# A change to a kernel

A Trainium2 kernel in raw Bass. Each change is traced through the code before it is run; then its result is given, and at the end why.

## The inputs

From the reference program:

~~~python
D_MODEL = 1024
BATCH = 1
SEQ = 256
DEPTH = 1
PLE_DIM = 256
DIFF_HEADS = 4
DIFF_HEAD_DIM = 64
DIFF_WIDTH = DIFF_HEADS * 2 * DIFF_HEAD_DIM
MOBA_HEADS = 8
MOBA_HEAD_DIM = 64
MOBA_WIDTH = MOBA_HEADS * MOBA_HEAD_DIM
MOBA_BLOCK = 256
MOBA_TOPK = 3
ROT_DIM = 16
ROPE_THETA = 500000.0
Q_CHUNK = 128
N_BRANCHES = 2
IN_COLS = 4 * DIFF_WIDTH + 4 * MOBA_WIDTH + N_BRANCHES * D_MODEL
EPS = 1e-6
SUBLN_EPS = 1e-5
D_MIX = D_MODEL
HEAD_DIM = 64
NSA_HEADS = 8
NSA_KV_HEADS = 2
NSA_WIDTH = NSA_HEADS * HEAD_DIM
KV_W = NSA_KV_HEADS * HEAD_DIM
CONV_GROUPS = 8
CONV_WIDTH = D_MIX - NSA_WIDTH
CONV_K = 3
CMP_BLK = 32
CMP_STRIDE = 16
SEL_BLK = 64
SEL_TOPN = 8
WINDOW = 512
Q_BLK = 64
FORCE_SCORE = 1e4
REL_BUCKETS = 32
REL_MAX_DIST = 128
PEER_HEADS = 8
PEER_NKEYS = 128
PEER_EXPERTS = PEER_NKEYS * PEER_NKEYS
PEER_QDIM = 128
PEER_TOPK = 16
PEER_CHUNK = 128
IN_COLS_2 = sum(IN_SIZES)
SPLIT_POINTS = tuple(int(v) for v in np.cumsum(IN_SIZES)[:-1])
def setup_inputs(seed=0):
    out = dict(first_inputs(seed))
    for name, value in second_inputs(seed + 1).items():
        if name != "x":
            out[name + "_2"] = value
    return out
def setup_inputs(seed=0):
    import zlib
    import numpy as np
    out = dict(_drawn_inputs(seed))
    spreads = {}
    factors = {'norm_g': 4.678,
     'lambda_k1': 6.171,
     'lambda_q2': 6.301,
     'lambda_k2': 2.765,
     'subln_g': 8.0,
     'ln_ffn_g_2': 4.019,
     'cmp_pe_k_2': 8.0,
     'cmp_pe_v_2': 3.416,
     'norm_attn_g_2': 4.507,
     'norm_conv_g_2': 4.831}
    for name, (base, spread) in spreads.items():
        noise = np.random.default_rng([zlib.crc32(name.encode()), seed]).standard_normal(out[name].shape)
        drawn = base * np.exp(spread * noise) if base else spread * noise
        out[name] = __import__('jax').numpy.asarray(drawn.astype(out[name].dtype))
    for name, factor in factors.items():
        out[name] = (out[name] * factor).astype(out[name].dtype)
    return out
~~~

## The kernel

This version passes the check below. Parts that the changes do not touch are left out, as marked.

~~~python
from contextlib import ExitStack
import numpy as np
import concourse.bass as bass
from concourse import mybir
F32 = mybir.dt.float32
F32R = mybir.dt.float32r
BF16 = mybir.dt.bfloat16
U32 = mybir.dt.uint32
ALU = mybir.AluOpType
ACT = mybir.ActivationFunctionType
AX = mybir.AxisListType.X
P = 128
T = 256
TT = T // P
D = 1024
KC = D // P
DH = 64
HEADS = 8
# ... lines 19 to 24 left out
EPS, SUBLN_EPS = 1e-6, 1e-5
# ... lines 26 to 34 left out
RING = 4
HSLOT = D // 2
TRI = P + T
# ... lines 38 to 41 left out
FIRST2 = [f"nq{b}" for b in range(4)] + ["kc", "vc", "ks", "kw", "nv", "gt"]
SLOTS_OF = {"dv": 4, "mv": 4, "nv": 2}
ROWS = {"dv": (4, 512, T), "mv": (4, 512, T), "nv": (2, T, T)}
def plan():
    steps = [("norm", 0), ("small",)]
    fill, mod = list(FILL1), list(range(24))
# ... lines 48 to 52 left out
    for p in range(8):
# ... lines 54 to 58 left out
        steps += [("proj", fill.pop(0))]
        steps.append(("pv", p))
# ... lines 61 to 68 stand in the diff
    steps += [("soft", 8), ("proj", fill.pop(0)), ("cmpt",)]
# ... lines 70 to 91 left out
STEPS, SLOTS = plan()
NSLOT = len(SLOTS)
SLOT_AT = {}
for _n, (_s, _i) in enumerate(SLOTS):
    SLOT_AT.setdefault(_s, _n)
SPLIT = {_n: _k for _k, _n in enumerate(n for n, (s, _) in enumerate(SLOTS) if s[0] not in ("ple", "cmpk", "cmpv"))}
NSPLIT = len(SPLIT)
SLOT_OF_SPLIT = {_k: _n for _n, _k in SPLIT.items()}
POOL_TILES = 48
QUADS = T // 4
COPY_LAG = 4
# ... lines 103 to 105 left out
PAR = {}
# ... lines 107 to 110 left out
    PAR[_name] = (_at, _at + _w)
    _at += _w
NPAR = _at
# ... lines 114 to 120 left out
def block_program(nc, x_t, p_t, params, consts, weights, c_rows, mods, w2k, w2v, pe, keys, u_t, v_rows, final_rows,
                  bias_dram, g_dram, out_t):
    with ExitStack() as ctx:
        def sb(name, shape, dt=F32):
            return ctx.enter_context(nc.sbuf_tensor(name, shape, dt))
        def sem(name):
            return ctx.enter_context(nc.semaphore(name))
        psum = ctx.enter_context(nc.psum_tensor("psum", [P, 8, 512], F32))
        arena = sb("arena", [P, P, T])
        ring = sb("ring", [P, RING, D])
        xres = sb("xres", [P, KC, T])
        w_hi = sb("w_hi", [P, 4, HSLOT], F32R)
        w_lo = sb("w_lo", [P, 4, HSLOT], F32R)
        h_hi = sb("h_hi", [P, KC, T], F32R)
        h_lo = sb("h_lo", [P, KC, T], F32R)
        s_sb = sb("s_sb", [P, TT * 2 * HEADS * NKEYS])
        par = sb("par", [P, NPAR])
        ident = sb("ident", [P, P])
        iota = sb("iota", [P, P])
        ones = sb("ones", [P, P])
        valid = sb("valid", [P, TT])
        mod = sb("mod", [P, 48])
        gm = sb("gm", [P, 2, KC])
        std = sb("std", [P, T])
        rstd = sb("rstd", [P, T])
        small = sb("small", [P, 64])
        nmax = sb("nmax", [P, 2, 4])
        sums = sb("sums", [P, 2, 4])
        rsum = sb("rsum", [P, 2, 4])
        gsig = sb("gsig", [P, TT, 24])
# ... lines 151 to 157 stand in the diff
            return arena[:, a, :] if n == 1 else arena[:, a:a + n, :]
        def flat(a, n):
            return arena[:, a:a + n, :].rearrange("p a b -> p (a b)")
        QK, RAW, DV, MV, SIL, SIG, OT = 0, 16, 32, 36, 40, 48, 64
        SC, PT, EX, SQ, MERGED, PLE, PTOK, TAB, MSK, REL = 72, 78, 88, 94, 102, 110, 118, 120, 122, 124
        SHEET, NQ, KS, KW, KCW, VCW, NV, CONV = 0, 16, 20, 21, 22, 25, 28, 30
        CSC, CPT, CBIAS, BD, H1, PROD = 42, 44, 46, 48, 50, 52
        QP = 112
# ... lines 166 to 172 stand in the diff
        best_v = blk(106).rearrange("p (i h k) -> p i h k", i=TT, h=HEADS)
# ... lines 174 to 179 left out
        rel_c = flat(REL, 4)[:, 0:TRI + 512]
# ... lines 181 to 192 left out
        def sc_of(p):
            return flat(SC + 3 * (p % 2), 3).rearrange("p (m c) -> p m c", m=2)
        def ex_of(p):
# ... lines 196 to 202 stand in the diff
        def cmp_of(k):
            return flat(P - 16 + 8 * k, 8).rearrange("p (h k a) -> p h k a", h=HEADS, k=TOPK)
# ... lines 205 to 229 left out
        def abuf(n):
            return psum[:, n % 2, 0:T]
# ... lines 232 to 238 left out
        sheet_in = sem("sheet_in")
# ... lines 240 to 246 left out
        rel_read = sem("rel_read")
        rel_done = sem("rel_done")
        a_done = sem("a_done")
        a_read = sem("a_read")
        v_done = sem("v_done")
        v_read = sem("v_read")
        mod_in = [sem(f"mod_in{i}") for i in range(2)]
        mod_done = sem("mod_done")
        mod_ready = sem("mod_ready")
# ... lines 256 to 259 left out
        half_used = sem("half_used")
        t_ready = sem("t_ready")
        th_done = sem("th_done")
        part_hi = sem("part_hi")
# ... lines 264 to 271 stand in the diff
        sin_done = sem("sin_done")
# ... lines 273 to 287 left out
        o_ready = sem("o_ready")
        x_ready = sem("x_ready")
# ... lines 290 to 334 left out
        a_order, v_order = [], []
# ... lines 336 to 342 stand in the diff
                a_order += [s + (j,) for j in range(TT)]
# ... lines 344 to 357 left out
            elif k == "mix":
                a_order += [s]
            if k == "merge":
# ... lines 361 to 373 stand in the diff
            return {"merge": (blk(OT + c), (sub_done, 3 * c + 3) if c < 4 else (o_ready, c - 3),
                              (a_done, filled("proj", "gb7"))),
# ... lines 376 to 415 left out
        first_2 = SPLIT[SLOT_AT[("proj", "nq0")]]
        WIDE = ("merge", "out1", "gate", "out2", "wq")
        def ahead(s):
            if s[0] == "soft":
                later = [x for x in STEPS[STEPS.index(s):] if x[0] == "proj"]
                return ahead(later[0]) if later else -1
            if s == ("scores", 9):
                return SPLIT[SLOT_AT[("proj", "cb0")]]
            if s == ("proj", "gt"):
                return SPLIT[SLOT_AT[s]]
# ... lines 426 to 437 stand in the diff
            def load_slot(n):
# ... lines 439 to 454 left out
            sp.dma_start(rel_c[0:33, :], consts[0:33, CST["rev"][0]:CST["fwd"][1]]).then_inc(small_in, 16)
            sp.dma_start(blk(PTOK, 2), p_t).then_inc(small_in, 16)
            sp.dma_start(c_act, c_rows).then_inc(small_in, 16)
            for n in range(2, RING):
# ... lines 459 to 465 stand in the diff
                    for w in range(2):
                        sp.dma_start(win_of(w)[:, 2, :], pe[w]).then_inc(cmp_in, 16)
                load_slot(n)
            def load_tile(src, base, s, n, waits):
# ... lines 470 to 505 left out
        def _(pe_):
# ... lines 507 to 510 left out
            def take_a(n):
                if n >= 2:
                    pe_.wait_ge(a_read, n - 1)
                return abuf(n)
            def take_v(n):
                if n >= 4:
                    pe_.wait_ge(v_read, n - 3)
                return vbuf(n)
            def mm(out, lhs, rhs, start, stop, **kw):
                return nc.tensor.matmul(out, lhs, rhs, start=start, stop=stop, **kw)
            def sum_squares(n, sq, chunks, ready):
                out = take_a(n)
                for c in range(chunks):
                    ready(c)
# ... lines 525 to 539 stand in the diff
                for c in range(chunks):
                    ready(c)
                    last = mm(out, w[:, width + c * P:width + c * P + P], rhs[:, c, :], c == 0, c == chunks - 1)
                last.then_inc(done, 1)
            def split_mms(out, half, at, rhs, first, last):
                w1, w0 = w_hi[:, half, at:at + P], w_lo[:, half, at:at + P]
                mm(out, w1, rhs[0], first, False)
                mm(out, w1, rhs[1], False, False)
                return mm(out, w0, rhs[0], False, last)
            def half_ready(k, b, low=None):
                pe_.wait_ge(hi_done, 2 * k + b + 1)
                who, value = low or ((lo0_done, lo1_done)[b], k + 1)
                pe_.wait_ge(who, value)
                return (2 * k + b) % 4
            def split_projection(n, k, ready, take=take_a, done=a_done):
                out = take(n)
                for b in range(2):
                    half = half_ready(k, b)
                    for c4 in range(4):
                        c = 4 * b + c4
# ... lines 560 to 565 stand in the diff
                pe_.wait_ge(a_read, filled("proj", rope_blocks[b]))
                out = take_v(VT[("rope", rope_blocks[b])])
                mm(out, perm, blk(RAW + b), True, True).then_inc(v_done, 1)
            pending = []
            for s in STEPS:
                kind = s[0]
# ... lines 572 to 598 stand in the diff
                    jobs, width, cols = ROWS[s[1]]
                    k0, slots = SPLIT[SLOT_AT[s]], SLOTS_OF.get(s[1], 1)
                    take, at, done = (take_v, VT, v_done) if jobs == 4 else (take_a, AT, a_done)
                    pe_.wait_ge(h_ready, 8 if jobs == 4 else 16)
                    out = [take(at[s + (j,)]) for j in range(jobs)]
                    each = HSLOT // width
                    for x in range(2 * slots):
                        half = half_ready(k0 + x // 2, x % 2)
                        for j in range(jobs):
# ... lines 608 to 616 left out
                            if x == 2 * slots - 1:
                                last.then_inc(done, 1)
                        if x < 2 * slots - 1:
# ... lines 620 to 626 stand in the diff
                            rope_turn(pending.pop(0))
                elif kind == "gates":
                    pe_.wait_ge(a_read, filled("proj", "gt"))
# ... lines 630 to 633 left out
                elif kind == "scores":
# ... lines 635 to 637 left out
                    if p < 8:
                        pe_.wait_ge(rope_done, 16)
                        pe_.wait_ge(v_read, VT[("proj", "mv", 3)] + 1)
                        base = QK if p < 4 else QK + 8
                        b = p % 4
# ... lines 643 to 649 stand in the diff
                    out = scb(p)
# ... lines 651 to 655 left out
                elif kind == "turn":
                    p = s[1]
                    pe_.wait_ge(probs_done, p + 1)
# ... lines 659 to 665 stand in the diff
                                                       ex_of(p)[:, m, c * P:c * P + P], ident[:, :])
# ... lines 667 to 717 left out
                elif kind in ("out1", "out2"):
                    for nb in range(KC):
                        split_projection(VT[s + (nb,)], SPLIT[SLOT_AT[s]] + nb, part_ready(kind), take_v, v_done)
                        if kind == "out2" and nb >= 2:
                            add_square(3, nb - 2)
                elif kind == "gate":
# ... lines 724 to 730 stand in the diff
                    pe_.wait_ge(a_read, filled("proj", ("kc", "vc")[which]))
# ... lines 732 to 738 left out
                elif kind in ("cmpk1", "cmpv1"):
# ... lines 740 to 751 left out
                    last.then_inc(a_done, 1)
# ... lines 753 to 758 stand in the diff
                                at = (i * 4 + r) * CMP_PAD
                                last = mm(psum[:, 6 + g, at:at + CMP_PAD], blk(NQ + r)[DH * g:DH * g + DH, P * i:P * i + P],
# ... lines 761 to 883 left out
        def _(act):
# ... lines 885 to 888 left out
            def square(src, dst, done):
                nc.scalar.activation(dst, src, ACT.Square).then_inc(done, 1)
# ... lines 891 to 920 left out
            def high_parts(kind, chunks):
                for c in chunks:
                    src, made, free = part_of(kind, c)
                    act.wait_ge(*made)
                    act.wait_ge(*free)
# ... lines 926 to 938 stand in the diff
                    for b in range(2):
# ... lines 940 to 942 left out
            for s in STEPS:
# ... lines 944 to 948 left out
                if kind in WIDE:
                    for j in range(KC):
# ... lines 951 to 953 left out
                        if kind == "gate":
                            act.wait_ge(v_read, VT[("merge", 2 * j + 1)] + 1)
                            empty(AT[s + (j,)], blk(SIG + j), ACT.Sigmoid)
# ... lines 957 to 963 stand in the diff
                    nc.scalar.activation(small[:, 2:4], small[:, 0:2], ACT.Exp).then_inc(cact_ready, 1)
                    nc.scalar.activation(c_act, c_act, ACT.Silu).then_inc(cact_ready, 1)
                elif kind == "norm":
                    k = s[1]
# ... lines 968 to 996 stand in the diff
                    act.wait_ge(a_done, AT[s] + 1)
                    nc.scalar.activation(gsig[:, :, :], abuf(AT[s]).rearrange("p (i n) -> p i n", i=TT)[:, :, 0:24],
# ... lines 999 to 1002 left out
                elif kind == "proj" and s[1] in ("kc", "vc"):
                    act.wait_ge(a_done, AT[s] + 1)
                    win = win_of(0 if s[1] == "kc" else 1)
                    for g in range(2):
                        src = abuf(AT[s])[DH * g:DH * g + DH, :]
# ... lines 1008 to 1040 left out
                elif kind == "pv":
                    p = s[1]
                    empty(AT[s], blk(OT + (p if p < 8 else 4 + (p - 9) // 2)))
                    if p < 4:
                        act.wait_ge(a_read, filled("pv", p))
                        act.wait_ge(a_done, filled("norm", 0, "ssq"))
# ... lines 1047 to 1053 stand in the diff
                        n = AT[s + (j,)]
                        act.wait_ge(a_done, n + 1)
                        nc.scalar.activation(flat(SQ + 2 * j, 2), psum[:, n % 2, :], ACT.Sqrt, scale=1.0 / P,
                                             bias=eps_c[:, 1:2]).then_inc(a_read, 1)
# ... lines 1058 to 1085 left out
                elif kind == "mix":
                    if s[1] == 0:
                        act.wait_ge(a_done, filled("gates"))
                        for b in range(4):
                            act.wait_ge(conv_done, b + 1)
# ... lines 1091 to 1097 stand in the diff
                elif kind == "route":
                    for n in range(2):
                        high_u(n, n, True)
                    for x in range(4):
                        i, first = x // 2, 4 * (x % 2)
# ... lines 1103 to 1192 left out
            for n in range(28, 48):
                high_v(n % 4, n, False)
                high_act(n % 4, n, None, False)
                if n < 32:
# ... lines 1197 to 1199 left out
                    nc.scalar.activation(x_rows[:, k // 2, half_of(k % 2)], psum[:, XBANKS[k], :], ACT.Copy).then_inc(xt_read, 1)
                if n in (40, 41):
                    b = n - 40
# ... lines 1203 to 1209 stand in the diff
                                     accum_out=small[:, 16 + k:17 + k]).then_inc(row_squared, 1)
# ... lines 1211 to 1214 left out
        def _(pool):
            def low(k, half, src, hi_value, done):
                pool.wait_ge(hi_done, hi_value)
                nc.gpsimd.tensor_tensor(w_lo[:, half, :], src, w_hi[:, half, :].bitcast(F32), ALU.subtract)\
                    .then_inc(done, 1)
            def load_mod(m):
                if m >= 2:
                    pool.wait_ge(mod_done, m - 1)
                pool.dma_start(flat(MODR[24 <= m < 40] + 4 * (m % 2), 4), mods[m]).then_inc(mod_in[m % 2], 16)
            k_lo = 0
            for s in STEPS:
                kind = s[0]
                while k_lo <= ahead(s):
                    src = ring[:, SLOT_OF_SPLIT[k_lo] % RING, HSLOT:D]
                    low(k_lo, (2 * k_lo + 1) % 4, src, 2 * k_lo + 2, lo1_done)
                    k_lo += 1
                if kind in WIDE:
                    for j in range(KC):
                        while k_lo <= ahead_in(s, j):
                            src = ring[:, SLOT_OF_SPLIT[k_lo] % RING, HSLOT:D]
# ... lines 1235 to 1238 left out
                            load_mod(m)
# ... lines 1240 to 1255 stand in the diff
                    skew = bass.AP(bias_dram.tensor, bias_dram.offset + P - 1,
                                   [[HEADS * TRI - 1, P], [TRI, HEADS], [1, T]])
                    pool.dma_start(sheet, skew).then_inc(sheet_in, 16)
                elif kind == "ple":
                    pool.wait_ge(a_done, filled("pv", 7))
                    load_mod(24)
                    load_mod(25)
                elif kind == "proj" and s[1] in rope_blocks:
                    b = rope_blocks.index(s[1])
# ... lines 1265 to 1270 stand in the diff
                        pool.wait_ge(inv_done, p + 1)
                    else:
                        pool.wait_ge(gated_done, p - 7)
                    for m in range(2):
                        for i in range(TT):
                            cols = slice(0, P) if i == 0 else slice(P, TRI)
                            n = 2 * m + i
# ... lines 1278 to 1285 stand in the diff
                        pool.wait_ge(a_read, filled("proj", f"ch{b}"))
                        nc.gpsimd.tensor_tensor(blk(CONV + 4 + b), blk(CONV + 4 + b), blk(CONV + 8 + b), ALU.mult)\
# ... lines 1288 to 1316 left out
        def _(dve):
# ... lines 1318 to 1320 left out
            def inverse(std_value, ready):
                dve.wait_ge(a_read, std_value)
                v.reciprocal(rstd[:, :], std[:, :]).then_inc(rstd_ready, 1)
                dve.wait_ge(rstd_ready, ready)
# ... lines 1325 to 1328 left out
            def modulation(m):
                dve.wait_ge(mod_in[m % 2], 16 * (m // 2 + 1))
                dve.wait_ge(cact_ready, 2)
                if m:
                    dve.wait_ge(mod_done, m)
                v.tensor_tensor_reduce(junk, flat(MODR[24 <= m < 40] + 4 * (m % 2), 4), c_act, 1.0, pcol("b_mod", m),
                                       ALU.mult, ALU.add, mod[:, m:m + 1]).then_inc(mod_done, 1)
            def rope(b):
# ... lines 1337 to 1339 left out
                v.tensor_tensor(tmp, vbuf(n), sin_t, ALU.mult).then_inc(v_read, 1)
                dve.wait_ge(v_read, n + 1)
                dve.wait_ge(cos_done, b + 1)
# ... lines 1343 to 1348 stand in the diff
                while k_lo <= last:
                    low(2 * k_lo % 4, ring[:, SLOT_OF_SPLIT[k_lo] % RING, 0:HSLOT], 2 * k_lo + 1)
                    k_lo += 1
# ... lines 1352 to 1357 left out
            for s in STEPS:
# ... lines 1359 to 1365 left out
                if kind == "small":
# ... lines 1367 to 1372 left out
                    v.tensor_tensor(small[:, 4:5], small[:, 3:4], small[:, 2:3], ALU.subtract).then_inc(lam_step, 1)
                    dve.wait_ge(lam_step, 3)
                    v.tensor_scalar(small[:, 5:6], small[:, 4:5], -LAM_INIT, None, ALU.add).then_inc(lam_step, 1)
# ... lines 1376 to 1442 stand in the diff
                    lows(NSPLIT - 1)
# ... lines 1444 to 1453 left out
                elif kind == "scores":
                    p = s[1]
# ... lines 1456 to 1461 stand in the diff
                        v.scalar_tensor_tensor(sc, scb(p), SCALE, m3, ALU.mult, ALU.add).then_inc(masked_done, 1)
                    else:
                        if p == 8:
                            dve.wait_ge(sheet_in, 32)
                        j = (p - 8) // 2
                        bias = sheet[:, j:j + 5:4, :]
# ... lines 1468 to 1529 left out
                elif kind == "out1":
                    for nb in range(KC):
                        lows(ahead_in(s, nb))
                        n = VT[s + (nb,)]
                        dve.wait_ge(v_done, n + 1)
# ... lines 1535 to 1540 stand in the diff
                        v.tensor_tensor(blk(PLE + nb), blk(PLE + nb), blk(SIG + nb), ALU.mult).then_inc(ple_step, 1)
                        dve.wait_ge(ple_step, nb + 1)
                        v.tensor_tensor(blk(MERGED + nb), xres[:, nb, :], blk(PLE + nb), ALU.add).then_inc(x_ready, 1)
                        if nb < KC - 1:
                            modulation(32 + nb)
                elif kind == "cmps":
# ... lines 1547 to 1550 left out
                    for g in range(2):
                        src = psum[:, 6 + g, 0:T].rearrange("p (i c) -> p i c", i=TT)
# ... lines 1553 to 1587 left out
                elif kind == "mix":
                    j = s[1]
# ... lines 1590 to 1596 stand in the diff
                        v.scalar_tensor_tensor(o, o, g, rstd[:, :], ALU.mult, ALU.mult).then_inc(o_ready, 1)
# ... lines 1598 to 1793 left out
    for base in (0, DH):
# ... lines 1795 to 1818 left out
    at = np.cumsum([0, 512, 128, 128, 128, 128, 128, 128, 24, 512, 512, 512])
# ... lines 1820 to 1854 left out
        elif k in ("cmpk", "cmpv"):
# ... lines 1856 to 1868 left out
    par = np.zeros((P, NPAR), np.float32)
    rel = np.ones((33, 8), np.float32)
# ... lines 1871 to 1900 left out
    bias_dram = nc.dram_tensor("bias_rows", (P, HEADS, TRI), F32, kind="Internal").ap()
# ... lines 1902 to 1907 left out
~~~

## The check

Each version is built for the chip and then run in the instruction-level simulator with its race detector on. The run must end, and the outputs must be finite and agree with the reference within bounds. A version can fail by a data race, a semaphore race, a deadlock, NaN or inf, wrong values, a read of memory that it has not written, or a refusal by the build. The simulator fills memory that was never written with NaN and refuses most reads of bytes that still belong to an earlier tile. The race detector takes semaphore waits and drains, with what follows from them, as order. Queue order serves between TensorE's matmuls and transposes, except in the row-tile case below; on another engine it does not order a compute instruction's write after an earlier compute instruction's read, whatever the distance. It also counts as data races, when nothing orders them, two engines on one PSUM bank and 32-partition quadrant, reads included; two matmuls from different row tiles of one tiling mode into one bank and quadrant; and two Pool instructions in which different Q7 cores both read or both write the same 16 partitions, the cores being counted from each operand's start partition. A wait on an engine's compute instruction covers its earlier compute instructions. Most reads of SBUF or PSUM bytes last written under another tensor's name are refused, padding included.

## Change 1, to the kernel above

~~~diff
--- before.py
+++ after.py
@@ -61,8 +61,10 @@
         if p == 4:
             steps.append(("subln",))
     steps += [("subh", 3), ("ple",), ("merge",), ("out1",), ("gate",)]
-    steps += [("norm", 1), ("bias", 0), ("norm", 2), ("bias", 1)]
-    steps += [("proj", n) for n in FIRST2]
+    steps += [("norm", 2)]
+    later = {"nq1": [("x1", 0), ("mod", 39)], "nq2": [("x1", 1)], "nq3": [("x1", 2)], "kc": [("x1", 3)], "vc": [("x1", 4)]}
+    for n in FIRST2:
+        steps += [("proj", n)] + later.get(n, [])
     steps += [("scores", 8), ("gates",), ("scores", 9), ("cmpk",), ("cmpv",)]
     fill = list(FILL2)
     steps += [("proj", fill.pop(0)), ("cmpk1",), ("cmpv1",), ("proj", fill.pop(0)), ("cmps",)]
@@ -151,7 +153,7 @@
         cst1 = sb("cst1", [P, 3, 16])
         top_v = sb("top_v", [P, 2, HEADS, TOPK])
         gsum = sb("gsum", [P, 3, TT * HEADS])
-        eps_c = sb("eps_c", [P, 2])
+        eps_c = sb("eps_c", [P, 3])
         def pcol(name, a=0, n=1):
             return par[:, PAR[name][0] + a:PAR[name][0] + a + n]
         def blk(a, n=1):
@@ -166,7 +168,7 @@
         MODR = MERGED, PT + 6
         XT, GROW, LROW, DIAG, YG = 0, 8, 12, 16, 20
         GT = SQ + 7
-        NTMP = SQ
+        NTMP = {0: SQ, 2: OT, 3: SQ}
         top_f = psum[:, 6, 0:T].rearrange("p (m h k) -> p m h k", m=2, h=HEADS)
         top_v1 = psum[:, 7, 0:P].rearrange("p (h k) -> p h k", h=HEADS)
         top_i = blk(105).bitcast(U32).rearrange("p (m h k) -> p m h k", m=2, h=HEADS)
@@ -196,7 +198,8 @@
             return flat(EX + 3 * (p % 2), 3).rearrange("p (m c) -> p m c", m=2)
         def pt_of(p):
             return flat(PT + 3 * (p % 3), 3).rearrange("p (m c) -> p m c", m=2)
-        bias_rows = flat(SC, 12).rearrange("p (h j) -> p h j", h=HEADS)
+        bias_rows = flat(SC, 2)[0:HEADS, 0:TRI]
+        gain_sq, gain_both = small[:, 32:40], small[:, 40:48]
         def scores_of(i):
             n = 2 * HEADS * NKEYS
             return s_sb[:, n * i:n * i + n].rearrange("p (m h k) -> p m h k", m=2, h=HEADS)
@@ -264,8 +267,12 @@
         part_lo = sem("part_lo")
         x1_ready = sem("x1_ready")
         squared = sem("squared")
-        ssq1_done = sem("ssq1_done")
-        std1_ready = sem("std1_ready")
+        both_ssq = sem("both_ssq")
+        x1_ssq = sem("x1_ssq")
+        both_std = sem("both_std")
+        x1_std = sem("x1_std")
+        x1_rstd = sem("x1_rstd")
+        gain_step = sem("gain_step")
         rstd_ready = sem("rstd_ready")
         h_ready = sem("h_ready")
         cos_done = sem("cos_done")
@@ -336,7 +343,7 @@
         for s in STEPS:
             k = s[0]
             if k == "norm":
-                a_order += [s + ("ssq",)] if s[1] != 1 else []
+                a_order += [s + ("ssq",)] if s[1] != 2 else []
             elif k == "proj" and s[1] in ("dv", "mv"):
                 v_order += [s + (j,) for j in range(4)]
             elif k == "proj" and s[1] in ROWS:
@@ -361,13 +368,11 @@
                 v_order += [s + (j,) for j in range(2 * KC)]
             if k in ("out1", "out2"):
                 v_order += [s + (j,) for j in range(KC)]
-            if k == "bias":
-                v_order += [("bias_row", 4 * s[1] + j) for j in range(4)]
         AT = {s: n for n, s in enumerate(a_order)}
         rope_blocks = [n for n in FIRST1 if n[1] in "qk" and n[0] in "dm"]
         VT = {s: n for n, s in enumerate(v_order)}
         NA, NVB = len(a_order), len(v_order)
-        NORM_BASE = {0: 0, 1: 8, 2: 16, 3: 24}
+        NORM_BASE = {0: 0, 2: 8, 3: 16}
         def filled(*s):
             return AT[s] + 1
         def part_of(kind, c):
@@ -426,12 +431,12 @@
             if s[0] == "small":
                 return 1
             if s[0] == "norm":
-                return first_2 if s[1] == 2 else -1
+                return first_2 + 1 if s[1] == 2 else -1
             if s[0] == "proj":
                 return SPLIT[SLOT_AT[s]] + SLOTS_OF.get(s[1], 1)
             return -1
         def ahead_in(s, job):
-            return min(SPLIT[SLOT_AT[s]] + job + 1, first_2 - 1 if s[0] == "gate" else NSPLIT - 1)
+            return min(SPLIT[SLOT_AT[s]] + job + 1, NSPLIT - 1)
         block = ctx.enter_context(nc.Block())
         @block.sync
         def _(sp):
@@ -459,7 +464,7 @@
                 load_slot(n)
             first2 = SLOT_AT[("proj", "nq0")]
             for n in range(RING, NSLOT):
-                if n == first2:
+                if n == first2 + 2:
                     sp.wait_ge(x_ready, KC)
                     sp.dma_start(w2s[:, 0, :], w2k).then_inc(cmp_in, 16)
                     sp.dma_start(w2s[:, 1, :], w2v).then_inc(cmp_in, 16)
@@ -525,15 +530,16 @@
                     last = mm(out, ones[:, :], sq[:, c, :], c == 0, c == chunks - 1)
                 last.then_inc(a_done, 1)
             def add_square(k, c):
-                if k == 1:
+                if k == 2:
                     if c == 0:
                         pe_.wait_ge(pt_done, 8)
-                    out = psum[:, 6, 0:T]
+                        pe_.wait_ge(gain_step, 2)
+                    out, lhs = psum[:, 6, 0:T], gain_sq[:, c:c + 1].to_broadcast([P, P])
                 else:
                     n = AT[("norm", 3, "ssq")]
-                    out = take_a(n) if c == 0 else abuf(n)
+                    out, lhs = take_a(n) if c == 0 else abuf(n), ones[:, :]
                 pe_.wait_ge(squared, NORM_BASE[k] + c + 1)
-                return mm(out, ones[:, :], blk(SQ + c), c == 0, c == KC - 1)
+                return mm(out, lhs, blk(SQ + c), c == 0, c == KC - 1)
             def projection(n, slot, chunks, width, rhs, ready, take, done):
                 w = slot_ready(slot)
                 out = take(n)
@@ -560,6 +566,19 @@
                         ready(c)
                         last = split_mms(out, half, c4 * P, (h_hi[:, c, :], h_lo[:, c, :]), c == 0, c == KC - 1)
                     last.then_inc(done if b else half_used, 1)
+            def split_pair(n, k, ready, take=take_a, done=a_done):
+                outs = [take(n + j) for j in range(2)]
+                for b in range(2):
+                    for c4 in range(4):
+                        c = 4 * b + c4
+                        for j in range(2):
+                            if c4 == 0:
+                                half_ready(k + j, b)
+                            ready(c)
+                            last = split_mms(outs[j], (2 * (k + j) + b) % 4, c4 * P, (h_hi[:, c, :], h_lo[:, c, :]),
+                                             c == 0, c == KC - 1)
+                            if c4 == 3:
+                                last.then_inc(done if b else half_used, 1)
             def part_ready(kind):
                 return lambda c: pe_.wait_ge(part_lo, PART_BASE[kind] + c + 1)
             def rope_turn(b):
@@ -572,27 +591,24 @@
                 if kind == "small":
                     pe_.wait_ge(small_in, 16 * 10)
                     rel = par[0:33, PAR["rel"][0]:PAR["rel"][1]]
+                    mm(psum[0:HEADS, 6, 0:TRI], rel, rel_c[0:33, 0:TRI], True, True)
                     for n in range(CMP_N + 8):
                         at = TRI - 16 * (n - 8) - 31 + 272
                         last = mm(psum[:, 7, n * HEADS:(n + 1) * HEADS], rel_c[0:33, at:at + P], rel, True, True)
                     last.then_inc(rel_done, 1)
-                elif kind == "bias":
-                    rel = par[0:33, PAR["rel"][0]:PAR["rel"][1]]
-                    for hd in range(4 * s[1], 4 * s[1] + 4):
-                        n = VT[("bias_row", hd)]
-                        take_v(n)
-                        lhs = rel[:, hd:hd + 1].to_broadcast([33, P])
-                        mm(psum[:, 2 + n % 4, 0:TRI], lhs, rel_c[0:33, 0:TRI], True, True).then_inc(v_done, 1)
                 elif kind == "norm":
                     k = s[1]
                     pe_.wait_ge(const_set, 1)
-                    if k in (0, 2):
-                        sum_squares(AT[s + ("ssq",)], blk(SQ, 8), KC,
-                                    lambda c, k=k: pe_.wait_ge(squared, NORM_BASE[k] + c + 1))
+                    if k == 0:
+                        sum_squares(AT[s + ("ssq",)], blk(SQ, 8), KC, lambda c: pe_.wait_ge(squared, c + 1))
                     else:
                         for c in (6, 7):
                             last = add_square(k, c)
-                        last.then_inc(ssq1_done if k == 1 else a_done, 1)
+                        last.then_inc(both_ssq if k == 2 else a_done, 1)
+                    if k == 2:
+                        for c in range(KC):
+                            last = mm(psum[:, 7, 0:T], ones[:, :], blk(SQ + c), c == 0, c == KC - 1)
+                        last.then_inc(x1_ssq, 1)
                 elif kind == "proj" and s[1] in ROWS:
                     while pending:
                         rope_turn(pending.pop(0))
@@ -620,7 +636,10 @@
                             last.then_inc(half_used, 1)
                 elif kind == "proj":
                     base = 0 if s[1] in FIRST1 + FILL1 else 8
-                    split_projection(AT[s], SPLIT[SLOT_AT[s]], lambda c, base=base: pe_.wait_ge(h_ready, base + c + 1))
+                    if s[1] == "nq0":
+                        split_pair(AT[s], SPLIT[SLOT_AT[s]], lambda c: pe_.wait_ge(h_ready, 8 + c + 1))
+                    elif s[1] != "nq1":
+                        split_projection(AT[s], SPLIT[SLOT_AT[s]], lambda c, base=base: pe_.wait_ge(h_ready, base + c + 1))
                     if s[1] in rope_blocks:
                         pending.append(rope_blocks.index(s[1]))
                         if len(pending) > 1:
@@ -643,7 +662,7 @@
                         q, k = blk(base + b), blk(base + 4 + b)
                     else:
                         pe_.wait_ge(a_read, filled("proj", "kw"))
-                        pe_.wait_ge(v_read, VT[("bias_row", 7)] + 1)
+                        pe_.wait_ge(v_read, VT["out1", KC - 1] + 1)
                         q, k = blk(NQ + (p - 8) // 2), blk(KS if p % 2 == 0 else KW)
                     if p >= 2:
                         pe_.wait_ge(masked_done, p - 1)
@@ -659,7 +678,7 @@
                     if p:
                         pe_.wait_ge(pt_done, p if p < 8 else p + 1)
                     if p == 0:
-                        pe_.wait_ge(rel_read, 1)
+                        pe_.wait_ge(rel_read, 2)
                     for m in range(1 if p < 4 else 2):
                         for c in range(3):
                             last = nc.tensor.transpose(turned[:, m, c * P:c * P + P],
@@ -724,7 +743,7 @@
                     for nb in range(KC):
                         split_projection(AT[s + (nb,)], SPLIT[SLOT_AT[s]] + nb, part_ready(kind))
                         if nb >= 2:
-                            add_square(1, nb - 2)
+                            add_square(2, nb - 2)
                 elif kind in ("cmpk", "cmpv"):
                     which = 0 if kind == "cmpk" else 1
                     w1 = slot_ready(SLOT_AT[s])
@@ -753,6 +772,8 @@
                 elif kind == "cmps":
                     pe_.wait_ge(a_read, filled("cmpk", 1))
                     pe_.wait_ge(pt_done, 8)
+                    pe_.wait_ge(x1_std, 1)
+                    pe_.wait_ge(both_std, 1)
                     for g in range(2):
                         for i in range(TT):
                             for r in range(4):
@@ -926,13 +947,12 @@
                     nc.scalar.activation(h_hi[:, c, :], src, ACT.Copy).then_inc(part_hi, 1)
             def norm_square(k, c):
                 if k:
-                    act.wait_ge(*{1: (x_ready, c + 1), 2: (x1_ready, c + 1),
-                                  3: (v_read, VT[("out2", c)] + 1)}[k])
-                if k == 1 and c == 0:
+                    act.wait_ge(*{2: (x_ready, c + 1), 3: (v_read, VT[("out2", c)] + 1)}[k])
+                if k == 2 and c == 0:
                     act.wait_ge(sub_done, 12)
                 if k and c == 0:
-                    act.wait_ge(*{1: (a_done, filled("subln", 1)), 2: (ssq1_done, 1), 3: (a_done, filled("mix", 1))}[k])
-                square(xres[:, c, :] if k != 1 else blk(MERGED + c), blk(SQ + c), squared)
+                    act.wait_ge(a_done, filled(*{2: ("subln", 1), 3: ("mix", 1)}[k]))
+                square(xres[:, c, :] if k != 2 else blk(MERGED + c), blk(SQ + c), squared)
             def highs(last):
                 nonlocal k_hi
                 while k_hi <= last:
@@ -957,7 +977,7 @@
                         if kind == "wq":
                             empty(AT[s + (j,)], blk(QP + j))
                         if kind in ("gate", "out2") and j:
-                            norm_square(1 if kind == "gate" else 3, j - 1)
+                            norm_square(2 if kind == "gate" else 3, j - 1)
                 if kind == "small":
                     act.wait_ge(small_in, 16 * 10)
                     act.wait_ge(lam_step, 2)
@@ -968,29 +988,34 @@
                     if k == 0:
                         act.wait_ge(x_in, 32)
                         act.wait_ge(const_set, 2)
-                    for c in range(KC) if k in (0, 2) else (KC - 1,):
+                    for c in {0: range(KC), 2: (), 3: (KC - 1,)}[k]:
                         norm_square(k, c)
                     if k:
-                        act.wait_ge(rstd_ready, {1: 1, 2: 2, 3: 5}[k])
-                    if k == 1:
-                        act.wait_ge(ssq1_done, 1)
-                        nc.scalar.activation(std[:, :], psum[:, 6, 0:T], ACT.Sqrt, scale=1.0 / D, bias=eps_c[:, 0:1])\
-                            .then_inc(std1_ready, 1)
+                        act.wait_ge(rstd_ready, {2: 1, 3: 4}[k])
+                    if k == 2:
+                        nc.scalar.activation(small[:, 56:58], eps_c[:, 0:2], ACT.Sqrt)
+                        act.wait_ge(both_ssq, 1)
+                        nc.scalar.activation(std[:, :], psum[:, 6, 0:T], ACT.Sqrt, scale=1.0 / D, bias=eps_c[:, 2:3])\
+                            .then_inc(both_std, 1)
                     else:
                         empty(AT[s + ("ssq",)], std[:, :], ACT.Sqrt, scale=1.0 / D, bias=eps_c[:, 0:1])
                     highs(ahead(s))
-                    if k != 1:
-                        first = {0: 0, 2: 8, 3: 16}[k]
-                        for c in range(KC):
-                            act.wait_ge(t_ready, first + c + 1)
-                            if c == 0 and k:
-                                act.wait_ge(*((a_done, filled("gate", 7)) if k == 2 else (v_done, VT["out2", 7] + 1)))
-                            if k:
-                                sh = (0 if k == 2 else 24) + c
-                                nc.scalar.activation(h_hi[:, c, :], blk(NTMP + c), ACT.Identity,
-                                                     bias=mod[:, sh:sh + 1]).then_inc(th_done, 1)
-                            else:
-                                nc.scalar.activation(h_hi[:, c, :], blk(NTMP + c), ACT.Copy).then_inc(th_done, 1)
+                    first = {0: 0, 2: 8, 3: 16}[k]
+                    for c in range(KC):
+                        act.wait_ge(t_ready, first + c + 1)
+                        if c == 0 and k:
+                            act.wait_ge(*((a_done, filled("gate", 7)) if k == 2 else (v_done, VT["out2", 7] + 1)))
+                        t = blk(NTMP[k] + c)
+                        if k:
+                            sh = (0 if k == 2 else 24) + c
+                            nc.scalar.activation(h_hi[:, c, :], t, ACT.Identity, bias=mod[:, sh:sh + 1]).then_inc(th_done, 1)
+                        else:
+                            nc.scalar.activation(h_hi[:, c, :], t, ACT.Copy).then_inc(th_done, 1)
+                elif s == ("x1", 0):
+                    act.wait_ge(x1_ssq, 1)
+                    act.wait_ge(x_ready, KC)
+                    nc.scalar.activation(blk(PLE), psum[:, 7, 0:T], ACT.Sqrt, scale=1.0 / D, bias=eps_c[:, 0:1])\
+                        .then_inc(x1_std, 1)
                 elif kind == "proj" and s[1] in ("dv", "mv"):
                     pass
                 elif kind == "gates":
@@ -1047,7 +1072,7 @@
                         square(blk(OT + p), blk(SQ + p), osq_done)
                     if p > 8:
                         act.wait_ge(a_read, filled("pv", p))
-                        act.wait_ge(a_done, filled("norm", 2, "ssq"))
+                        act.wait_ge(x1_ssq, 1)
                         square(blk(OT + 4 + (p - 9) // 2), blk(SQ + 4 + (p - 9) // 2), osq_done)
                 elif kind == "subln":
                     for j in range(2):
@@ -1091,7 +1116,7 @@
                             square(blk(OT + b), blk(SQ + b), osq_done)
                     else:
                         high_parts("out2", range(4))
-                    act.wait_ge(rstd_ready, 3 + s[1])
+                    act.wait_ge(rstd_ready, 2 + s[1])
                     empty(AT[s], std[:, :], ACT.Sqrt, scale=1.0 / 512, bias=eps_c[:, 0:1])
                     if s[1]:
                         high_parts("out2", range(4, KC))
@@ -1203,7 +1228,7 @@
                     act.wait_ge(gate_row_done, b + 1)
                     nc.scalar.activation(gate_row[:, half_of(b)], psum[:, XBANKS[b], :], ACT.Copy).then_inc(gate_row_read, 1)
             act_tiles(48, P)
-            nc.scalar.activation(small[:, 60:62], eps_c[:, :], ACT.Sqrt)
+            nc.scalar.activation(small[:, 60:62], eps_c[:, 0:2], ACT.Sqrt)
             for k in range(4):
                 act.wait_ge(x3_ready, k + 1)
                 nc.scalar.activation(y_gated[:, k // 2, half_of(k % 2)], x_rows[:, k // 2, half_of(k % 2)], ACT.Square,
@@ -1240,16 +1265,14 @@
                 elif kind == "small":
                     load_mod(0)
                     load_mod(1)
-                elif kind == "mod" and s[1] + 2 not in (24, 25, 48, 49):
+                elif kind == "mod" and s[1] + 2 not in (24, 25, 41, 48, 49):
                     load_mod(s[1] + 2)
                 elif s == ("scores", 9):
                     pool.wait_ge(x1_ready, KC)
+                    pool.wait_ge(t_ready, 2 * KC)
                     pool.wait_ge(squared, 2 * KC)
                     load_mod(40)
                     load_mod(41)
-                elif kind == "bias" and s[1]:
-                    pool.wait_ge(v_read, VT[("bias_row", 7)] + 1)
-                    pool.dma_start(bias_dram, bias_rows).then_inc(sheet_in, 16)
                 elif s == ("proj", "vc"):
                     pool.wait_ge(sheet_in, 16)
                     pool.wait_ge(turn_done, 8)
@@ -1265,6 +1288,10 @@
                     pool.wait_ge(small_in, 16 * 10)
                     pool.wait_ge(a_read, filled(*s))
                     nc.gpsimd.tensor_tensor(blk(QK + b), blk(RAW + b), cos_t, ALU.mult).then_inc(cos_done, 1)
+                    if s[1] == "dq1":
+                        pool.wait_ge(rel_read, 1)
+                        pool.dma_start(bias_dram.rearrange("p h j -> h p j"),
+                                       bias_rows.unsqueeze(1).to_broadcast([HEADS, P, TRI])).then_inc(sheet_in, 16)
                 elif kind == "soft" and s[1] >= 4:
                     p = s[1]
                     if p < 8:
@@ -1278,8 +1305,11 @@
                             e = ex_of(p)[:, m, cols]
                             last = nc.gpsimd.tensor_scalar(e, e, rsum[:, p % 2, n:n + 1], 1.0, ALU.mult, ALU.mult)
                     last.then_inc(probs_done, 1)
-                elif kind == "norm" and s[1] == 1:
+                elif kind == "norm" and s[1] == 2:
                     pool.wait_ge(x_ready, KC)
+                    pool.wait_ge(squared, 2 * KC - 1)
+                    m = blk(MERGED + KC - 1)
+                    nc.gpsimd.tensor_tensor(blk(SQ + KC - 1), m, m, ALU.mult).then_inc(squared, 1)
                     nc.gpsimd.memset(blk(BD, 3), 0.0).then_inc(zero_set, 1)
                 elif kind == "conv":
                     for b in s[1:]:
@@ -1343,6 +1373,7 @@
                 v.tensor_tensor(blk(QK + b), blk(QK + b), tmp, ALU.add).then_inc(rope_done, 1)
             v.memset(ones[:, :], 1.0).then_inc(const_set, 1)
             v.memset(eps_c[:, 0:1], EPS)
+            v.memset(eps_c[:, 2:3], EPS * EPS)
             v.memset(eps_c[:, 1:2], SUBLN_EPS).then_inc(const_set, 1)
             def lows(last):
                 nonlocal k_lo
@@ -1376,67 +1407,64 @@
                     v.tensor_scalar(small[:, 6:7], pcol("subln_g"), 1.0 - LAM_INIT, None, ALU.mult).then_inc(lam_step, 1)
                     cb = s_sb[:, 1536:2048].rearrange("p (i h n) -> p i h n", i=TT, h=HEADS)
                     v.memset(s_sb[:, 1536:2048], NEG).then_inc(const_set, 1)
+                    fg = pcol("final_g", 0, KC)
+                    v.tensor_tensor(gain_sq, fg, fg, ALU.mult).then_inc(gain_step, 1)
+                    dve.wait_ge(gain_step, 1)
+                    v.tensor_scalar(gain_sq, gain_sq, EPS, None, ALU.add).then_inc(gain_step, 1)
                     dve.wait_ge(const_set, 3)
                     dve.wait_ge(rel_done, 1)
+                    v.tensor_copy(bias_rows, psum[0:HEADS, 6, 0:TRI]).then_inc(rel_read, 1)
                     for i in range(TT):
                         src = psum[:, 7, 8 * (1 - i) * HEADS:(8 * (1 - i) + CMP_N) * HEADS]
                         last = v.tensor_copy(cb[:, i, :, 0:CMP_N], src.rearrange("p (n h) -> p h n", h=HEADS))
                     last.then_inc(rel_read, 1)
-                elif kind == "bias":
-                    dve.wait_ge(mod_done, 39)
-                    for hd in range(4 * s[1], 4 * s[1] + 4):
-                        n = VT[("bias_row", hd)]
-                        dve.wait_ge(v_done, n + 1)
-                        v.tensor_copy(bias_rows[:, hd, :], psum[:, 2 + n % 4, 0:TRI]).then_inc(v_read, 1)
-                    if s[1]:
-                        modulation(39)
                 elif kind == "norm":
                     k = s[1]
                     if k == 0:
                         dve.wait_ge(x_in, 32)
-                    if k >= 2:
-                        dve.wait_ge(mod_done, (24, 48)[k - 2])
-                        at = (8, 32)[k - 2]
-                        v.scalar_tensor_tensor(gm[:, k - 2, :], mod[:, at:at + 8], 1.0,
-                                               pcol(("ln_mix_g", "ln_ffn_g")[k - 2], 0, 8), ALU.add, ALU.mult)\
+                    if k == 3:
+                        dve.wait_ge(mod_done, 48)
+                        v.scalar_tensor_tensor(gm[:, 1, :], mod[:, 32:40], 1.0, pcol("ln_ffn_g", 0, 8), ALU.add, ALU.mult)\
                             .then_inc(mod_ready, 1)
-                        dve.wait_ge(mod_ready, k - 1)
-                    if k == 1:
+                        dve.wait_ge(mod_ready, 3)
+                        dve.wait_ge(o_ready, 12)
+                    if k == 2:
                         dve.wait_ge(h_ready, 8)
                         dve.wait_ge(x_ready, 8)
                         dve.wait_ge(a_done, filled("gate", KC - 1))
-                    if k == 2:
-                        dve.wait_ge(x1_ready, 8)
-                    if k == 3:
-                        dve.wait_ge(o_ready, 12)
-                    if k == 1:
-                        dve.wait_ge(std1_ready, 1)
+                        dve.wait_ge(both_std, 1)
                         v.reciprocal(rstd[:, :], std[:, :]).then_inc(rstd_ready, 1)
                         dve.wait_ge(rstd_ready, 2)
                     else:
-                        inverse(filled(*s, "ssq"), {0: 1, 2: 3, 3: 6}[k])
+                        inverse(filled(*s, "ssq"), {0: 1, 3: 5}[k])
                         lows(ahead(s))
-                    if k == 1:
-                        for c in range(KC):
-                            v.scalar_tensor_tensor(xres[:, c, :], blk(MERGED + c), pcol("final_g", c), rstd[:, :],
-                                                   ALU.mult, ALU.mult).then_inc(x1_ready, 1)
-                        continue
                     first = {0: 0, 2: 8, 3: 16}[k]
                     for c in range(KC + 1):
                         if c < KC:
-                            t = blk(NTMP + c)
-                            gain = pcol("norm_g", c) if k == 0 else gm[:, k - 2, c:c + 1]
-                            v.scalar_tensor_tensor(t, xres[:, c, :], gain, rstd[:, :], ALU.mult, ALU.mult)\
+                            t = blk(NTMP[k] + c)
+                            gain = {0: pcol("norm_g", c), 2: gain_both[:, c:c + 1], 3: gm[:, 1, c:c + 1]}[k]
+                            src = blk(MERGED + c) if k == 2 else xres[:, c, :]
+                            v.scalar_tensor_tensor(t, src, gain, rstd[:, :], ALU.mult, ALU.mult)\
                                 .then_inc(t_ready, 1)
                         if c:
                             dve.wait_ge(th_done, first + c)
-                            t, hi, lo = blk(NTMP + c - 1), h_hi[:, c - 1, :].bitcast(F32), h_lo[:, c - 1, :]
+                            t, hi, lo = blk(NTMP[k] + c - 1), h_hi[:, c - 1, :].bitcast(F32), h_lo[:, c - 1, :]
                             if k:
                                 sh = (0 if k == 2 else 24) + c - 1
                                 v.scalar_tensor_tensor(lo, t, mod[:, sh:sh + 1], hi, ALU.add, ALU.subtract)\
                                     .then_inc(h_ready, 1)
                             else:
                                 v.tensor_tensor(lo, t, hi, ALU.subtract).then_inc(h_ready, 1)
+                        if c == 2:
+                            lows(ahead(s))
+                elif s == ("x1", 0):
+                    dve.wait_ge(x1_std, 1)
+                    v.reciprocal(blk(PLE + 1), blk(PLE)).then_inc(x1_rstd, 1)
+                    dve.wait_ge(x1_rstd, 1)
+                elif kind == "x1":
+                    for c in range(2 * s[1] - 2, 2 * s[1]):
+                        v.scalar_tensor_tensor(xres[:, c, :], blk(MERGED + c), pcol("final_g", c), blk(PLE + 1),
+                                               ALU.mult, ALU.mult).then_inc(x1_ready, 1)
                 elif kind == "mod":
                     modulation(s[1])
                 elif kind == "wq":
@@ -1456,6 +1484,8 @@
                     dve.wait_ge(scores_done, p + 1)
                     if p >= 2:
                         dve.wait_ge(exp_done, 4 * (p - 1))
+                    if p == 0:
+                        dve.wait_ge(sheet_in, 16)
                     sc = sc_of(p)
                     if p < 8:
                         m3 = bc(mask.unsqueeze(1), [P, 2, TRI])
@@ -1535,6 +1565,12 @@
                         v.tensor_tensor(xres[:, nb, :], vbuf(n), xres[:, nb, :], ALU.add).then_inc(v_read, 1)
                         modulation(24 + nb)
                 elif kind == "gate":
+                    dve.wait_ge(mod_done, 24)
+                    v.scalar_tensor_tensor(gm[:, 0, :], mod[:, 8:16], 1.0, pcol("ln_mix_g", 0, 8), ALU.add, ALU.mult)\
+                        .then_inc(mod_ready, 1)
+                    dve.wait_ge(mod_ready, 1)
+                    v.tensor_tensor(gain_both, gm[:, 0, :], pcol("final_g", 0, 8), ALU.mult).then_inc(mod_ready, 1)
+                    dve.wait_ge(mod_ready, 2)
                     for nb in range(KC):
                         lows(ahead_in(s, nb))
                         dve.wait_ge(a_read, filled(*s, nb))
@@ -1590,7 +1626,7 @@
                     if j:
                         low_parts("out2", range(4))
                         dve.wait_ge(o_ready, 8)
-                    inverse(filled(*s), 4 + j)
+                    inverse(filled(*s), 3 + j)
                     for c in range(4):
                         g = pcol(("conv_g", "attn_g")[j], c)
                         o = blk(OT + 4 * j + c)
~~~

### Trace

1. Hunks in order.
 - Plan: `norm 1` and both `bias` steps go; `norm 2` stays. `x1` steps and `("mod", 39)` are placed after the projections nq1 to vc.
 - `eps_c` widens to 3 columns. `NTMP` becomes a dict with OT for norm 2. `bias_rows` becomes 8 partitions at SC; gains sit in `small` 32:48.
 - Semaphores: `both_ssq`, `x1_ssq`, `both_std`, `x1_std`, `x1_rstd`, `gain_step` replace two.
 - Orders: norm 2 leaves `a_order`, bias rows leave `v_order`, `NORM_BASE` is renumbered.
 - `ahead` of norm 2 becomes `first_2 + 1`; the gate cap goes. SP's wait moves to `first2 + 2`.
 - PE: weighted `add_square` in bank 6, ones sum in bank 7, `split_pair`, bias matmul in bank 6.
 - ACT: norm 2 with `both_ssq`, then `x1` Sqrt into PLE.
 - Pool: bias DMA at dq1, square of chunk 7 in norm 2, changed `load_mod` guards.
 - DVE: gains, direct norm 2, `x1` products, renumbered `rstd_ready`.

2. Arithmetic. With m the merged rows, x1 = m·g·r1 and r1 = 1/sqrt(mean m² + eps). The second norm gives m·g / sqrt(mean(m²g²) + eps(mean m² + eps)), that is, weights g² + eps and bias eps². `gain_sq` is g² + EPS and `eps_c[:, 2:3]` is `EPS * EPS`. `gain_both` is gm·g. The algebra holds.

3. First bytes of new operands. Is `eps_c[:, 2:3]` written before ACT reads it? Its memset precedes the one that brings `const_set` to 2, and ACT waits for 2 in norm 0. `gain_sq` has `gain_step` 2, awaited at `c == 0`. `gain_both` is read by DVE after `dve.wait_ge(mod_ready, 2)`; norm 3 then waits for 3. Counts agree: 1, 2, 3.

4. Bias rows. PE writes `psum[0:HEADS, 6, 0:TRI]`, 384 fp32 = 1536 bytes, inside one 2 KiB bank. `rel_done` is raised by a later matmul, and the Trainium skill's TensorE page has matmuls complete in program order. DVE copies and raises `rel_read` to 1, then 2. The first turn now waits for 2. Pool's DMA waits for 1, and scores 0 waits `sheet_in` 16 before overwriting SC. Other early users of SC, if any, stand in left-out lines.

5. Orders and counts. With bias rows gone, p >= 8 scores wait for `VT["out1", KC - 1] + 1`, the last remaining v entry before them. Eight removed entries leave n % 4 unchanged. Norm 2 leaving `a_order` flips n % 2 for later entries, but the printed users go through `abuf` and `n % 2`. `rstd_ready` runs 1 (norm 0), 2 (norm 2), 3 and 4 (mix), 5 (norm 3); waits 2+j and 3+j match.

6. `split_pair`. For k = first_2 the four halves are (2k)%4, (2k+1)%4, (2k+2)%4, (2k+3)%4, all distinct. `half_used` rises for k then k+1, and `a_done` for n then n+1. Step nq1 is skipped on PE. The pair needs both slots split beforehand, which is why `ahead` gives `first_2 + 1`.

7. Who splits slot first_2 + 1, and when? The gate's last trip has `ahead_in` = SPLIT of gate + 7 + 1. With eight gate slots ahead of nq0 this is first_2, so gate prefetches first_2 only. Slot first_2 + 1 is first asked for at norm 2.

8. Pool at norm 2. The loop top is printed: `while k_lo <= ahead(s):` runs before the kind branches and has no exception for norm. With k_lo = first_2 + 1 it calls `low(k_lo, ..., 2 * k_lo + 2, lo1_done)`, whose first line is `pool.wait_ge(hi_done, hi_value)`, that is hi_done >= 2·first_2 + 4. Only after that does Pool reach the norm branch with the multiply into `blk(SQ + KC - 1)` and its `.then_inc(squared, 1)`.

9. ACT at norm 2. `for c in {..., 2: (), ...}` squares nothing, so chunk 7 is Pool's alone. ACT then does the dummy Sqrt, `act.wait_ge(both_ssq, 1)`, the Sqrt to `std`, and only then `highs(ahead(s))`, the call that raises `hi_done` for first_2 + 1.

10. PE at norm 2. `for c in (6, 7): last = add_square(k, c)` and `last.then_inc(both_ssq ...)`. For c = 7 the wait is `squared >= NORM_BASE[2] + 8` = 16. In the gate ACT supplied c = 0..6, so squared stands at 8 + 7 = 15, and the sixteenth comes from Pool.

11. Does the chain close on itself? Pool's low waits for ACT's high of first_2 + 1; ACT's high stands behind `both_ssq`; PE's `both_ssq` needs squared 16; the sixteenth stands behind Pool's low. Each engine issues in program order and a wait blocks what follows. That is a cycle of three engines, unless ACT makes the high parts earlier.

12. Could ACT do so at its loop top, in left-out lines? `ahead` returns -1 for norm 0 and norm 3, so `highs(ahead(s))` inside the norm branch has work only for norm 2. A loop-top call covering norm would make it useless. DVE likewise places its own `lows(ahead(s))` inside the norm at `c == 2`. The printed lines therefore put the high of first_2 + 1 after `both_ssq`. The loop-top lines themselves are not printed, which leaves some doubt.

13. Did the old version have this cycle? There `ahead` of norm 2 was first_2, and ACT squared all eight chunks of norm 2 itself. Pool's low merely waited; nobody in that chain waited for Pool. The Pool square together with its place after the low is what is new.

14. Remaining places. `load_mod(40)` overwrites MERGED after `x1_ready` 8, `t_ready` 16 and `squared` 16, which cover its readers. Mod 41 is excluded from the step `("mod", 39)`, so it loads once. NTMP in OT follows the gate, and PE's merge waits on `part_lo` cover the OT part readers. The square over SQ+7 follows squared 15, which follows ACT's wait for subln's a_done. PLE is rewritten after `x_ready` KC. Bank 7's ones sum follows the `pt_done` 8 wait, and cmps waits both std semaphores before reusing banks 6 and 7.

15. Weighing. The arithmetic and the counts close. The Pool low for first_2 + 1, ACT's late high and the PE wait for squared 16 form a cycle on every schedule, since each link is a semaphore wait or program order. No race met earlier is printed. The forecast is a hang in norm 2, with the unprinted ACT loop top as the only escape.

Verdict before the run: it deadlocks (chance of passing: 17 in 100).

### Result

The version deadlocked.

~~~text
DeadlockException: Deadlock detected!
simulate(): machine quiescent with 54 timeline(s) still parked — deadlock:
  core 0 I-10745: parked on SemWait { wait: SyncWait { sync_type: semaphore, id: 136, ant_name: Some("both_std"), wait_mode: sem_ge_imm, wait_value: Some(1), wait_reg: None }, receive_overhead_ns: 7 }
  core 0 I-297: parked on SemWait { wait: SyncWait { sync_type: semaphore, id: 124, ant_name: Some("lo0_done"), wait_mode: sem_ge_imm, wait_value: Some(74), wait_reg: None }, receive_overhead_ns: 0 }
  core 0 I-3559: parked on SemWait { wait: SyncWait { sync_type: semaphore, id: 133, ant_name: Some("squared"), wait_mode: sem_ge_imm, wait_value: Some(16), wait_reg: None }, receive_overhead_ns: 29 }
[cut]
~~~

## Trying a fix

Step 11 found it. `squared` 16 is PE's wait for chunk 7, `both_std` 1 is DVE's; `lo0_done` 74 is likely a ring reload behind DVE. The rest is cut. ACT must raise `hi_done` before `both_ssq`; one call there keeps Pool's order.

~~~diff
--- before.py
+++ after.py
@@ -995,4 +995,5 @@
                     if k == 2:
                         nc.scalar.activation(small[:, 56:58], eps_c[:, 0:2], ACT.Sqrt)
+                        highs(ahead(s))
                         act.wait_ge(both_ssq, 1)
                         nc.scalar.activation(std[:, :], psum[:, 6, 0:T], ACT.Sqrt, scale=1.0 / D, bias=eps_c[:, 2:3])\
~~~

ACT now makes both high parts of `first_2 + 1` before it waits for `both_ssq`. They need a loaded ring slot and halves last read by gate work, neither of which needs `squared` 16. Pool's low then passes, its square follows, and PE goes on. The later `highs` call finds nothing left. The risk is a race hidden behind the hang, in the new uses of OT, PLE or banks 6 and 7, where left-out lines decide. Chance of passing: 72 in 100.

The patched version passed the check.

The pass confirms that the high parts of `first_2 + 1`, made before the `both_ssq` wait, open the ring; a cure, though the patched version was not run on a chip. "ACT must raise `hi_done` before `both_ssq`" is too strong: Pool's multiply could instead go ahead of its `while`. What the patch changes is ACT's order: the `std` Sqrt now stands behind that slot's load and high parts, as Pool's square, behind its low, already did in change 1. The `lo0_done` reading was a guess at left-out lines.

## Why change 1 failed

The rule comes from the code: an engine does not pass an unmet wait, so a ring of such waits never opens. What protected these lines before was that ACT squared all eight chunks of `norm` 2 itself, and nobody in that chain waited for Pool. A chip would hang too: the waits are in the program, and the Trainium skill's page on debugging hangs lists unsatisfiable semaphore waits as a cause. Not run there.

The trace in hindsight. Steps 8 to 11 hold and decided it. Step 12 rested on the left-out ACT loop top, and step 7 on a gate of eight slots directly before nq0. The hang settles the first doubt: no earlier high freed the ring. The patched version only adds a `highs` call on ACT, and its pass bears out that this high came too late. It also shows that the remaining places of steps 2 to 6 and 14 pass the check in the simulator.

To carry over. When a change moves one piece of a reduction to another engine, check what that engine does earlier in the same step, prefetch loops at the loop top included, and whether those waits depend on the reduction's own result.
